# A change to a kernel

A Trainium2 kernel in raw Bass. Each change is traced through the code before it is run; then its result is given, and at the end why.

## The inputs

From the reference program:

~~~python
D_MODEL = 2048
BATCH = 1
SEQ = 512
DEPTH = 1
CHUNK = 64
D_RNN = D_MODEL
LRU_HEADS = 8
LRU_BLOCK = D_RNN // LRU_HEADS
LRU_C = 8.0
CONV_W = 4
D_POOL = D_MODEL // 2
POOL_WINDOWS = (2, 4, 8, 16)
POOL_GROUPS = len(POOL_WINDOWS)
POOL_GW = D_POOL // POOL_GROUPS
N_BRANCH = 2
D_IN = 2 * D_RNN + D_POOL + N_BRANCH * D_MODEL
D_FF = 5632
FFN_CONV_W = 3
N_ADA = 6
EPS = 1e-6
kernel_name = "hybrid_rglru_pool_streaming_trunk"
_drawn_inputs = setup_inputs
def setup_inputs(seed: int = 0) -> dict:
    key = jax.random.key(seed)
    ks = jax.random.split(key, 32)
    L, D = DEPTH, D_MODEL
    f32 = jnp.float32
    def nrm(k, shape, fan_in, mult=1.0):
        return jax.random.normal(k, shape, f32) * (mult * fan_in ** -0.5)
    def small(k, shape, s=0.02):
        return jax.random.normal(k, shape, f32) * s
    u = jax.random.uniform(ks[10], (L, D_RNN), f32, 0.9, 0.999)
    sig = u ** (1.0 / LRU_C)
    lam = jnp.log(sig) - jnp.log1p(-sig)
    return {
        "x": jax.random.normal(ks[0], (BATCH, SEQ, D), f32),
        "c": jax.random.normal(ks[1], (BATCH, D), f32),
        "ada_w": nrm(ks[2], (L, D, N_ADA * D), D, 0.5),
        "ada_b": small(ks[3], (L, N_ADA * D)),
        "norm_mix_g": 1.0 + small(ks[4], (L, D)),
        "w_in": nrm(ks[5], (L, D, D_IN), D),
        "b_in": small(ks[6], (L, D_IN)),
        "conv_w": nrm(ks[7], (L, CONV_W, D_RNN), CONV_W),
        "conv_b": small(ks[8], (L, D_RNN)),
        "lru_wa": nrm(ks[9], (L, LRU_HEADS, LRU_BLOCK, LRU_BLOCK), LRU_BLOCK),
        "lru_ba": small(ks[11], (L, D_RNN)),
        "lru_wx": nrm(ks[12], (L, LRU_HEADS, LRU_BLOCK, LRU_BLOCK), LRU_BLOCK),
        "lru_bx": small(ks[13], (L, D_RNN)),
        "lru_lambda": lam,
        "pool_w": nrm(ks[14], (L, POOL_GROUPS, POOL_GW, POOL_GW), POOL_GW),
        "pool_b": small(ks[15], (L, D_POOL)),
        "pool_scale": 1.0 + small(ks[16], (L, D_POOL), 0.1),
        "proj_a": nrm(ks[17], (L, D_RNN, D), D_RNN),
        "proj_b": nrm(ks[18], (L, D_POOL, D), D_POOL),
        "w_out": nrm(ks[19], (L, D, D), D),
        "norm_ffn_g": 1.0 + small(ks[20], (L, D)),
        "w_up": nrm(ks[21], (L, D, 2 * D_FF), D),
        "ffn_conv_w": nrm(ks[22], (L, FFN_CONV_W, 2 * D_FF), FFN_CONV_W),
        "ffn_conv_b": small(ks[23], (L, 2 * D_FF)),
        "w_down": nrm(ks[24], (L, D_FF, D), D_FF),
        "final_g": 1.0 + small(ks[25], (D,)),
    }
def setup_inputs(seed=0):
    import zlib
    import numpy as np
    out = dict(_drawn_inputs(seed))
    spreads = {}
    factors = {'norm_mix_g': 8.0,
     'b_in': 4.934,
     'conv_b': 4.944,
     'lru_wa': 2.674,
     'lru_ba': 45.294,
     'lru_bx': 21.689,
     'pool_b': 22.136,
     'pool_scale': 3.803,
     'norm_ffn_g': 8.0,
     'ffn_conv_b': 8.0,
     'final_g': 2.718}
    for name, (base, spread) in spreads.items():
        noise = np.random.default_rng([zlib.crc32(name.encode()), seed]).standard_normal(out[name].shape)
        drawn = base * np.exp(spread * noise) if base else spread * noise
        out[name] = jnp.asarray(drawn.astype(out[name].dtype))
    for name, factor in factors.items():
        out[name] = (out[name] * factor).astype(out[name].dtype)
    return out
~~~

## The kernel

This version passes the check below. Parts that the changes do not touch are left out, as marked.

~~~python
import concourse.bass as bass
from concourse import mybir
from contextlib import ExitStack
F32 = mybir.dt.float32
F32R = mybir.dt.float32r
ALU = mybir.AluOpType
ACT = mybir.ActivationFunctionType
P = 128
KB = 1024
QT = 4
UC = 256
EPS = 1e-6
LRU_C = 8.0
WINDOWS = (2, 4, 8, 16)
PAD = 16
# ... lines 16 to 21 stand in the diff
        self.sem, self.n, self.i, self.per = sem, 0, None, 0
    def done(self, instruction):
        self.n += 1
        instruction.then_inc(self.sem, 1)
    def wait(self, engine):
        engine.wait_ge(self.sem, self.n if self.i is None else self.i * self.per + self.n)
    def loop(self, i, per):
        self.i, self.per, self.first = i, per, self.n
# ... lines 30 to 33 left out
def trunk_kernel(nc, x, c, ada_w, ada_b, norm_mix_g, w_in, b_in, conv_w, conv_b, lru_wa, lru_ba, lru_wx,
                 lru_bx, lru_lambda, pool_w, pool_b, pool_scale, proj_a, proj_b, w_out, norm_ffn_g, w_up,
                 ffn_conv_w, ffn_conv_b, w_down, final_g, out):
    S, D = x.shape[1], x.shape[2]
    NT = D // P
    ST = S // P
    NQ = NT // QT
    DF = w_down.shape[1]
    GROUPS = DF // P // QT
    HEADS = lru_wa.shape[1]
    TAPS = conv_w.shape[1]
    PAIRS = NT // 2
    PT = pool_b.shape[1] // P
# ... lines 47 to 49 left out
    U_GB0 = U_P3 + NQ
    U_PW = U_GB0 + NQ
    U_GB1 = U_PW + 2
    U_B = U_GB1 + NQ
    B_SEG = 6
    B_TURNS = 3
    EARLY = 2
    R_BLOCK = EARLY + 2 * B_TURNS
# ... lines 58 to 60 left out
    R_HEADS = 4
    R_TURNS = HEADS // R_HEADS
    U_M = U_R + R_SEG * HEADS
    U_O = U_M + 8 * PAIRS
    U_F = U_O + 4 * PAIRS
    U_L = U_F + 16
    F_SEG = 24
    U_D = U_L + F_SEG * (GROUPS - 1)
# ... lines 69 to 73 left out
    pa_v, pb_v, ada_v = rows(proj_a[0]), rows(proj_b[0]), rows(ada_w[0])
# ... lines 75 to 79 left out
    resid_spill = nc.dram_tensor("resid_spill", (P, NT, S), F32, kind="Internal").ap()
# ... lines 81 to 90 left out
    NP = len(packs)
    place, pack_rows, param_loads = {}, [], []
    for n, pack in enumerate(packs):
        at = 0
# ... lines 95 to 102 left out
    with ctx:
        def sem(name):
            return ctx.enter_context(nc.semaphore(name))
        base = -(-nc.sbuf_base // 64) * 64
        top = [0]
        def at(name, shape, dt, offset):
            size = 4
            for n in shape[1:]:
                size *= n
            top[0] = max(top[0], offset + size)
            return nc.alloc_sbuf_tensor_at(name, shape, dt, offset=base + offset)
# ... lines 114 to 116 left out
        col_hi = at("col_hi", [P, NT, S], F32R, A)
        col_lo = at("col_lo", [P, NT, S], F32R, A + 32 * KB)
# ... lines 119 to 127 left out
        yb_hi = at("yb_hi", [P, PT, S], F32R, B)
        yb_lo = at("yb_lo", [P, PT, S], F32R, B + 16 * KB)
        pool_hi = at("pool_hi", [P, PT, S], F32R, B2)
        pool_lo = at("pool_lo", [P, PT, S], F32R, B2 + 16 * KB)
        resid = at("resid", [P, NT, S], F32, B)
        u_hi = at("u_hi", [P, QT, S], F32R, B2)
        u_lo = at("u_lo", [P, QT, S], F32R, B2 + 8 * KB)
        sq = at("sq", [P, 2, S], F32, B2 + 16 * KB)
        sq_sum = at("sq_sum", [P, S], F32, B2 + 20 * KB)
# ... lines 137 to 164 left out
        K = W + (RAW + 2 * SPLIT) * UNIT
        par = at("par", [P, NP * P], F32, K)
        mod = at("mod", [P, 6 * NT], F32, K + 4 * NP * P)
        K2 = K + 4 * NP * P + 24 * NT
        ident = at("ident", [P, P], F32, K2)
        ones = at("ones", [P, P], F32, K2 + 512)
        K3 = K2 + 1024
        names = ["cact", "gain1", "gain2", "lam_abs", "lam_neg", "sig_l", "ser_s", "ser_s2", "ser_p", "rate", "neg_rate"]
        small = {n: at(n, [P, NT], F32, K3 + 4 * NT * k) for k, n in enumerate(names)}
        row_sq = at("row_sq", [P, ST], F32, K3 + 4 * NT * len(names))
        row_rstd = at("row_rstd", [P, ST], F32, K3 + 4 * NT * len(names) + 32)
# ... lines 176 to 182 stand in the diff
        assert base + top[0] <= nc.sbuf_usable_end, (base + top[0], nc.sbuf_usable_end)
        ps = ctx.enter_context(nc.psum_tensor("ps", [P, 8, S], F32))
        def col(name, t, n=1):
# ... lines 186 to 189 left out
            return tensor[:, t:t + n] if isinstance(t, int) else tensor[:, bass.ds(t, n)]
        SH1, SC1, GT1, SH2, SC2, GT2 = (k * NT for k in range(6))
        w_loaded = [sem(f"w_loaded{k}") for k in range(RAW)]
# ... lines 193 to 199 stand in the diff
        std_rows, rstd_spread = sem("std_rows"), sem("rstd_spread")
        x_turned, xT_ready, xn_ready = sem("x_turned"), sem("xT_ready"), sem("xn_ready")
        mac0, reduced0, mod0_ready, gain1_ready = sem("mac0"), sem("reduced0"), sem("mod0_ready"), sem("gain1_ready")
        h_ready, h_hi, h_lo = sem("h_ready"), sem("h_hi"), sem("h_lo")
        spilled = sem("spilled")
        z_ready, pool_f, pool_hi_ready, pool_lo_ready = sem("z_ready"), sem("pool_f"), sem("pool_hi_ready"), sem("pool_lo_ready")
        yb_f, yb_hi_ready, yb_lo_ready = sem("yb_f"), sem("yb_hi_ready"), sem("yb_lo_ready")
        gate_ready, pb_made = sem("gate_ready"), sem("pb_made")
        mac, reduced, mod_ready = sem("mac"), sem("reduced"), sem("mod_ready")
        rate_in, lam_sig, rate_ready = sem("rate_in"), sem("lam_sig"), sem("rate_ready")
        r_ready, tanh_ready = sem("r_ready"), sem("tanh_ready")
        xr_ready, xr_hi_ready, xr_lo_ready = sem("xr_ready"), sem("xr_hi_ready"), sem("xr_lo_ready")
        gates_ready, decay_ready, decay_sq = sem("gates_ready"), sem("decay_ready"), sem("decay_sq")
# ... lines 213 to 219 stand in the diff
        uf_ready, u_hi_ready, u_lo_ready, down_added = sem("uf_ready"), sem("u_hi_ready"), sem("u_lo_ready"), sem("down_added")
        scaled_ready, turned, rows_ready = sem("scaled_ready"), sem("turned"), sem("rows_ready")
        sum3, var3, std3, rstd3 = sem("sum3"), sem("var3"), sem("std3"), sem("rstd3")
        rows_act, rows_dve, out_stored = sem("rows_act"), sem("rows_dve"), sem("out_stored")
        steps_v = sem("steps_v")
        first_blocks = [b for q in range(NQ) for b in (SC1 // QT + q, SH1 // QT + q)]
        LATER = GT1 // QT
        CH = NT // CHUNK
# ... lines 228 to 231 left out
        split_due = {QC * (q + 1) + k: 3 * q + 2 + r for q in range(NQ - 1) for r, k in enumerate(SPLIT_AFTER)}
        h_lo_due = {QC * (q + 1) + H_LO_AFTER: q for q in range(NQ - 1)}
        B_FEED = (0, 1, 2, 3)
        R_FEED = (0, 1, 2, 4)
# ... lines 236 to 242 stand in the diff
            return sum(k % RAW == u % RAW and k <= u for k in LRU_UNITS), 1
        def win_of(p):
            return (win_a, win_b)[p % 2]
        def span(start, n):
            return slice(start, start + n) if isinstance(start, int) else bass.ds(start, n)
        block = ctx.enter_context(nc.Block())
        @block.sync
        def _(sp):
            def load(u, src, i=None, n=0, dst=None):
                if i is not None:
                    sp.wait_ge(lo_made, i * n + (u - RAW + 1))
                elif u >= RAW:
                    sp.wait_ge(lo_made, u - RAW + 1)
# ... lines 256 to 304 left out
            with sp.Fori(0, R_TURNS) as i:
                for head in range(R_HEADS):
                    for k in range(R_SEG):
                        u, n = U_R + head * R_SEG + k, R_SEG * R_HEADS
                        tile = i * (2 * R_HEADS) + 2 * head
                        if k == 6:
                            rows_of = bass.ds(sp.snap(tile), 2)
                            load(u, wa_v[:, rows_of, :], i, n, w_raw[:, u % RAW, 0:2])
                            sp.dma_start(w_raw[:, u % RAW, 2:4], wx_v[:, rows_of, :]).then_inc(w_loaded[u % RAW], 16)
                        else:
                            load(u, win(tile, k) if k < 4 else win(tile + GT, k - 4 if k < 6 else k - 5), i, n)
            with sp.Fori(0, PAIRS) as i:
                for k in range(8):
                    load(U_M + k, win(i * 2 + GA, k) if k < 4 else
                         pa_v[:, (k - 4) * QT:(k - 3) * QT, bass.ds(sp.snap(i * UC), UC)], i, 8)
            def out_unit(k, d):
                return wout_v[:, k * QT:(k + 1) * QT, span(at_reg(d * UC), UC)]
            for k in range(4):
# ... lines 323 to 330 stand in the diff
                    for k in range(4):
                        load(U_O + 8 + half * 4 + k, out_unit(k, i * 2 + (half + 2)), i, 8)
            def up(q, g, p):
                return wup_v[:, q * QT:(q + 1) * QT, span(at_reg(g * (QT * P) + ((p // 2) * UC + (p % 2) * DF)), UC)]
# ... lines 335 to 350 left out
        def _(pool):
# ... lines 352 to 357 left out
            pool.wait_ge(rstd_ready, 1)
            for t in range(NT):
                pool.tensor_tensor(xn[:, t], xT[:, t], rstd_bc[:], ALU.mult).then_inc(xn_ready, 1)
# ... lines 361 to 365 left out
            for g, win_ in enumerate(WINDOWS):
                for t in range(win_ - 1):
                    last = pool.memset(count_fix[:, g, :, t:t + 1], win_ / (t + 1.0))
            last.then_inc(pads_ready, 1)
# ... lines 370 to 381 stand in the diff
                        pe.matmul(o, wh, hi(k), start=start and a == 0, stop=False)
                        pe.matmul(o, wh, lo(k), start=False, stop=False)
                        mm = pe.matmul(o, wl, hi(k), start=False, stop=stop and a == len(ks) - 1)
                if last:
                    mm.then_inc(unit_done, 1)
            def banks(b):
                return [ps[:, b], ps[:, b + 1]]
            def tiles(hi, lo, q):
                return (lambda k: hi[:, q * QT + k]), (lambda k: lo[:, q * QT + k])
            def over_model(u, b, hi, lo, i=None, n=0, nq=NQ, qs=None):
                for q in range(nq) if qs is None else qs:
                    products(u + q, banks(b), *tiles(hi, lo, q), start=q == 0, stop=q == nq - 1, i=i, n=n)
            pe.wait_ge(const_ready, 3)
            pe.wait_ge(params_in, 16 * len(param_loads))
            for n in range(NP):
                r = pack_rows[n]
                mm = pe.transpose(ps[:, 6 + n // 4, (n % 4) * P:(n % 4) * P + r], pack_in[0:r, n], ident[0:r, 0:r])
            mm.then_inc(par_turned, 1)
            for s in range(ST):
                pe.wait_ge(x_in[s], 16)
            for t in range(NT):
                if t >= 4:
                    pe.wait_ge(xT_ready, t - 3)
# ... lines 405 to 410 stand in the diff
                    mm = pe.matmul(ps[:, 7, b * QT + m:b * QT + m + 1], ada_acc0[:, b % 2, m * P:(m + 1) * P],
                                   ones[:, 0:1], start=True, stop=True)
                mm.then_inc(reduced0, 1)
            def reduce(seg, bank, i=None, segs=0):
                pe.wait_ge(mac, NT * (seg + 1) if i is None else i * (segs * NT) + NT * (seg + 1))
                for m in range(QT):
                    mm = pe.matmul(ps[:, bank, m:m + 1], ada_acc[:, m * P:(m + 1) * P], ones[:, 0:1], start=True, stop=True)
# ... lines 418 to 426 stand in the diff
                pe.wait_ge(h_lo, q + 1)
                for p in range(3):
                    products(3 * q + p, banks(2 * p), *tiles(col_hi, col_lo, q), start=q == 0, stop=q == NQ - 1)
                    if q < NQ - 1 and p != 1:
                        reduce0(2 * q + 2 + p // 2)
            pe.wait_ge(mod0_ready, 2 * NQ)
# ... lines 433 to 438 left out
            for g, b in enumerate((2, 4, 6, 0)):
                if g == 3:
                    pe.wait_ge(gate_ready, 1)
                products(U_PW + g // 2, banks(b), (lambda k, g=g: pool_hi[:, 2 * g + k]),
                         (lambda k, g=g: pool_lo[:, 2 * g + k]), ks=range(2), slot_of=[2 * (g % 2), 2 * (g % 2) + 1],
                         last=g % 2 == 1, wait=g % 2 == 0)
# ... lines 445 to 473 stand in the diff
            for q in range(NQ):
                pe.wait_ge(mg_lo, 2 * (q + 1))
                over_model(U_O, 0, col_hi, col_lo, qs=(q,))
            over_model(U_O + 4, 2, col_hi, col_lo)
# ... lines 478 to 488 stand in the diff
                    base_ = 0 if i is not None else 8 * (GROUPS - 1)
                    pe.wait_ge(down_added, base_ + d - 1 if i is None else i * 8 + (d - 1))
                products(u + d, banks(4 + 2 * (d % 2)), lambda k: u_hi[:, k], lambda k: u_lo[:, k], i=i, n=F_SEG)
            with pe.Fori(0, GROUPS - 1) as i:
                over_model(U_L, 0, col_hi, col_lo, i, F_SEG)
                pe.wait_ge(u_lo_ready, i * 2 + 2)
# ... lines 495 to 499 left out
            def turn(d):
                pe.wait_ge(scaled_ready, d + 1)
                if d >= 2:
                    pe.wait_ge(rows_ready, d - 1)
                for s in range(ST):
                    for m in range(2):
# ... lines 506 to 523 stand in the diff
                need = 16 * (u // RAW + 1 + extra)
                act.wait_ge(w_loaded[u % RAW], need if i is None else i * (16 * (n // RAW + extra_n)) + need)
                if u >= SPLIT:
                    act.wait_ge(unit_done, u - 1 if i is None else i * n + (u - 1))
                act.activation(w_hi[:, u % SPLIT], w_raw[:, u % RAW], ACT.Copy).then_inc(hi_made, 1)
# ... lines 529 to 542 stand in the diff
                a_.then_inc(sem_, 1)
            act.wait_ge(par_ready, 1)
            act.activation(small["cact"][:], col("c", 0, NT), ACT.Sigmoid).then_inc(sig_c, 1)
            for s in range(ST):
# ... lines 547 to 552 left out
            act.activation(row_rstd[:], row_rstd[:], ACT.Sqrt).then_inc(std_rows, 1)
# ... lines 554 to 580 left out
                split(9 + p + 2)
                pool_in(p, 2 * p)
            def position(u, extra=0):
# ... lines 584 to 590 stand in the diff
            for u in range(U_GB0, U_PW):
                position(u)
            act.wait_ge(rate_in, 1)
            act.activation(small["sig_l"][:], small["lam_abs"][:], ACT.Sigmoid, scale=-1.0).then_inc(lam_sig, 1)
            biased([gate_b[:, 0, m] for m in range(2)], 0, ACT.Sigmoid, "b_in", GB, gate_ready)
            for k in range(2):
                position(U_PW + k)
                for g in (2 * k, 2 * k + 1):
                    act.wait_ge(yb_f, g + 1)
                    act.activation(yb_hi[:, 2 * g:2 * g + 2], ybf[:], ACT.Copy).then_inc(yb_hi_ready, 1)
# ... lines 601 to 603 left out
            def store_pb(j, i=None):
                start = 2 * j if i is None else act.snap(i * 4 + 2 * j)
                act.wait_ge(pb_made, j + 1 if i is None else i * 2 + (j + 1))
                act.dma_start(pool_spill[:, span(start, 2)], pbf[:]).then_inc(spilled, 16)
            with act.Fori(0, B_TURNS) as i:
                for half in range(2):
                    for k in range(B_SEG):
                        split(U_B + half * B_SEG + k + 2, i, 2 * B_SEG)
# ... lines 612 to 618 stand in the diff
            for k in range(4):
                split(U_B2 + k + 2)
                if k % 2:
                    store_pb(2 * B_TURNS + k // 2)
            with act.Fori(0, R_TURNS) as i:
                n = R_SEG * R_HEADS
                for head in range(R_HEADS):
                    seg, tile = R_BLOCK + head, i * (2 * R_HEADS) + 2 * head
                    nth = i * R_HEADS + (head + 1)
                    for k in range(R_SEG):
# ... lines 629 to 635 stand in the diff
                            act.activation(xr_hi[:], xr[:], ACT.Copy).then_inc(xr_hi_ready, 1)
                        if k == 6:
                            biased([decay[:, m] for m in range(2)], 4, ACT.Sigmoid, "ba", tile, r_ready)
                            biased([inp[:, m] for m in range(2)], 6, ACT.Sigmoid, "bx", tile, gates_ready)
                            act.wait_ge(gates_ready, nth)
# ... lines 641 to 679 left out
            with act.Fori(0, 3) as i:
                for half in range(2):
                    for k in range(4):
                        split(U_O + 8 + half * 4 + k + 2, i, 8, TWO)
# ... lines 684 to 690 stand in the diff
                               scale=small["gain2"][:, t:t + 1]).then_inc(h2_ready, 1)
                act.wait_ge(h2_ready, t + 1)
                act.activation(col_hi[:, t], h2f[:, t % QT], ACT.Copy).then_inc(h2_hi, 1)
            def conv_post(pair, b, nth, i, g4):
                buf = conv_l if pair % 2 else conv_a
                if pair >= 2:
                    act.wait_ge(u_lo_ready if pair % 2 else silu_ready, 1 if i is None else i * 2 + 3)
# ... lines 698 to 752 left out
        def _(v):
            own = Steps(steps_v)
# ... lines 755 to 761 left out
            for n in range(NP):
                last = v.tensor_copy(par[:, n * P:n * P + pack_rows[n]], ps[:, 6 + n // 4, (n % 4) * P:(n % 4) * P + pack_rows[n]])
# ... lines 764 to 767 left out
            cact = small["cact"]
            v.tensor_tensor(cact[:], cact[:], col("c", 0, NT), ALU.mult).then_inc(cact_ready, 1)
            v.wait_ge(cact_ready, 1)
            def mac_chunk0(n):
# ... lines 772 to 776 left out
                for r in range(CHUNK):
                    t = k * CHUNK + r
                    w = ada_stage0[:, n % STAGE0, r]
                    if t == 0:
                        v.tensor_scalar(acc, w, cact[:, 0:1], None, ALU.mult).then_inc(mac0, 1)
                    else:
                        v.wait_ge(mac0, NT * b + t)
                        v.scalar_tensor_tensor(acc, w, cact[:, t:t + 1], acc, ALU.mult, ALU.add).then_inc(mac0, 1)
            def mod0(b):
                v.wait_ge(reduced0, b + 1)
                t = first_blocks[b] * QT
                if b % 2 == 0:
                    own.done(v.tensor_tensor(mod[:, t:t + QT], ps[:, 7, b * QT:(b + 1) * QT], col("ada_b", t, QT), ALU.add))
                    own.wait(v)
                    k = t - SC1
                    v.scalar_tensor_tensor(small["gain1"][:, k:k + QT], mod[:, t:t + QT], 1.0, col("g_mix", k, QT),
                                           ALU.add, ALU.mult).then_inc(mod0_ready, 1)
# ... lines 794 to 799 stand in the diff
            for n in range(QC * NQ):
                mac_chunk0(n)
                if n == 7:
                    v.wait_ge(sq_rows, ST)
# ... lines 804 to 814 stand in the diff
                if n == SPLIT_FIRST:
                    split(0)
                    split(1)
                if n % CH == 2 and n > CH:
# ... lines 819 to 828 left out
            def pool_windows(p):
# ... lines 830 to 833 left out
                for r in range(p + 1):
# ... lines 835 to 837 left out
                    own.wait(v)
                    src, step = dst, 2 * step
                own.done(v.tensor_tensor(src[:, :, PAD:2 * PAD], src[:, :, PAD:2 * PAD], count_fix[:, p], ALU.mult))
                own.wait(v)
                assert src is win_of(p)
                v.scalar_tensor_tensor(src[:, :, PAD:], src[:, :, PAD:], 1.0 / WINDOWS[p], z[:, :, PAD:], ALU.mult,
# ... lines 844 to 863 stand in the diff
                v.wait_ge(reduced, seg + 1 if i is None else i * segs + (seg + 1))
                v.tensor_tensor(mod[:, span(t, QT)], ps[:, bank, 0:QT], col("ada_b", tb, QT), ALU.add).then_inc(mod_ready, 1)
            def position(u):
# ... lines 867 to 875 stand in the diff
            for u in range(U_P3, U_GB0):
                position(u)
            pool_windows(3)
            sm = small
            def step_(ins):
                own.done(ins)
                own.wait(v)
# ... lines 883 to 899 left out
            for k in range(2):
                position(U_PW + k)
                for g in (2 * k, 2 * k + 1):
                    if g:
                        v.wait_ge(yb_lo_ready, g)
                    for m in range(2):
                        last = v.tensor_scalar(ybf[:, m], ps[:, (2, 4, 6, 0)[g] + m], col("pool_b", 2 * g + m),
                                               col("pool_s", 2 * g + m), ALU.add, ALU.mult)
                    last.then_inc(yb_f, 1)
# ... lines 909 to 912 left out
            def share_b(j, i=None, b=4):
                v.wait_ge(gate_ready, j + 1 if i is None else i * 2 + (j + 1))
                v.wait_ge(spilled, 16 * (j + 1) if i is None else i * 32 + 16 * (j + 1))
                v.tensor_tensor(pbf[:], ps[:, b:b + 2], gate_b[:, j % 2], ALU.mult).then_inc(pb_made, 1)
            with v.Fori(0, B_TURNS) as i:
                for half in range(2):
                    for k in range(B_SEG):
# ... lines 920 to 929 stand in the diff
                    share_b(2 * B_TURNS + k // 2, b=(4, 2)[k // 2])
            with v.Fori(0, R_TURNS) as i:
                n = R_SEG * R_HEADS
                own.loop(i, R_HEADS * (TAPS - 1 + 3))
                for head in range(R_HEADS):
                    seg, tile = R_BLOCK + head, i * (2 * R_HEADS) + 2 * head
# ... lines 936 to 943 stand in the diff
                                w_at = tile + (TAPS - 1 - tap) * NT
                                for m in range(2):
                                    src = z[:, m, PAD - tap:PAD + S - tap]
                                    if tap == 0:
                                        last = v.tensor_scalar(xr[:, m], src, col("conv_w", w_at + m), col("conv_b", tile + m),
                                                               ALU.mult, ALU.add)
                                    else:
                                        last = v.scalar_tensor_tensor(xr[:, m], src, col("conv_w", w_at + m), xr[:, m],
# ... lines 952 to 954 left out
                            last.then_inc(xr_ready, 1)
                            v.wait_ge(xr_hi_ready, nth)
                            low(xr_lo[:], xr[:], xr_hi[:], xr_lo_ready)
                        if k == 6:
                            v.wait_ge(gates_ready, nth)
                            step_(v.tensor_tensor(inp[:], inp[:], xr[:], ALU.mult))
                        if k == 7:
# ... lines 962 to 968 stand in the diff
                            for m in range(2):
                                last = v.tensor_tensor_scan(z[:, m, PAD:], decay[:, m], inp[:, m], 0.0, ALU.mult, ALU.add)
                            step_(last)
                            v.wait_ge(gelu_ready, nth)
                            v.tensor_tensor(gelu[:], z[:, :, PAD:], gelu[:], ALU.mult).then_inc(ya_f, 1)
                            v.wait_ge(ya_hi_ready, nth)
# ... lines 975 to 980 stand in the diff
                for k in range(8):
                    split(U_M + k + 2, i, 8)
                    if k == 7:
                        v.wait_ge(gate_ready, i + (PAIRS + 1))
# ... lines 985 to 998 left out
            def add_out(d, b, i=None):
                tile = 2 * d if i is None else i * 4 + 2 * d
                for m in range(2):
                    r = resid[:, 2 * d + m] if i is None else resid[:, bass.ds(v.snap(tile + m), 1)].rearrange("p a s -> p (a s)")
                    last = v.scalar_tensor_tensor(r, ps[:, b + m], cols(mod, tile + (GT1 + m)), r, ALU.mult, ALU.add)
                last.then_inc(x2_ready, 1)
# ... lines 1005 to 1007 left out
            for k in range(8):
                if k < 3:
                    merge_lo(2 * k + 2)
                    merge_lo(2 * k + 3)
                if k == 3:
# ... lines 1013 to 1020 stand in the diff
                    for k in range(4):
                        split(U_O + 8 + half * 4 + k + 2, i, 8)
                        if k == 3:
# ... lines 1024 to 1032 stand in the diff
                v.tensor_tensor(h2f[:, t % QT], resid[:, t], rstd_bc[:], ALU.mult).then_inc(xn2_ready, 1)
            def h2_low(t):
                v.wait_ge(h2_hi, t + 1)
                low(col_lo[:, t], h2f[:, t % QT], col_hi[:, t], h2_lo)
            def conv_taps(pair, b, nth, g4):
                buf = conv_l if pair % 2 else conv_a
                v.wait_ge(tap_ready, nth)
                for tap in (1, 2):
                    for m in range(2):
                        tile = (2 * (pair // 2) + m + (pair % 2) * (DF // P)) + g4
                        last = v.scalar_tensor_tensor(buf[:, m, tap:], ps[:, b + m, 0:S - tap],
# ... lines 1044 to 1047 left out
                last.then_inc(conv_ready, 1)
            def make_u(pair, nth_conv, nth_silu, nth):
                k = pair // 2
                v.wait_ge(conv_ready, nth_conv)
                v.wait_ge(silu_ready, nth_silu)
# ... lines 1053 to 1067 stand in the diff
                    xn2(k + QT)
                    h2_low(k + QT)
                split(U_F + k + 2)
# ... lines 1071 to 1075 left out
            with v.Fori(0, GROUPS - 1) as i:
# ... lines 1077 to 1086 left out
                own.end(GROUPS - 1)
            step_(v.memset(sq_sum[:], 0.0))
            for d in range(8):
# ... lines 1090 to 1096 stand in the diff
            v.wait_ge(std3, 1)
            v.reciprocal(row_rstd[:], row_rstd[:]).then_inc(rstd3, 1)
            v.wait_ge(rstd3, 1)
            for s in range(0, ST, 2):
                v.tensor_scalar(rows_out[:, s], rows_out[:, s], row_rstd[:, s:s + 1], None, ALU.mult).then_inc(rows_dve, 1)
_INS = ['x', 'c', 'ada_w', 'ada_b', 'norm_mix_g', 'w_in', 'b_in', 'conv_w', 'conv_b', 'lru_wa', 'lru_ba', 'lru_wx',
# ... lines 1103 to 1123 left out
~~~

## The check

Each version is built for the chip and then run in the instruction-level simulator with its race detector on. The run must end, and the outputs must be finite and agree with the reference within bounds. A version can fail by a data race, a semaphore race, a deadlock, NaN or inf, wrong values, a read of memory that it has not written, or a refusal by the build. The simulator fills memory that was never written with NaN and refuses most reads of bytes that still belong to an earlier tile.

## Change 1, to the kernel above

~~~diff
--- before.py
+++ after.py
@@ -16,6 +16,7 @@
 RAW, SPLIT = 4, 2
 STAGE0 = 7
 CHUNK = 2
+STAGE = 4
 MC = 512
 class Steps:
     def __init__(self, sem):
@@ -176,7 +177,7 @@
         K4 = K3 + 4 * NT * len(names) + 64
         ada_acc = at("ada_acc", [P, MC], F32, K4)
         rstd_bc = at("rstd_bc", [P, S], F32, K4)
-        ada_stage = at("ada_stage", [P, 2, CHUNK, MC], F32, K4 + 4 * MC)
+        ada_stage = at("ada_stage", [P, STAGE, MC], F32, K4 + 4 * MC)
         rstd_wide = at("rstd_wide", [P, ST, P], F32, K4 + 4 * MC)
         gate_a = at("gate_a", [P, 2, S], F32, K4 + 4 * MC)
         pb_in = at("pb_in", [P, 2, S], F32, K4 + 4 * MC + PAIR)
@@ -193,7 +194,7 @@
         hi_made, lo_made, unit_done = sem("hi_made"), sem("lo_made"), sem("unit_done")
         params_in, x_in = sem("params_in"), [sem(f"x_in{s}") for s in range(ST)]
         ada0_in = [sem(f"ada0_in{k}") for k in range(STAGE0)]
-        ada_in = [sem(f"ada_in{k}") for k in range(2)]
+        ada_in = [sem(f"ada_in{k}") for k in range(STAGE)]
         const_ready, pads_ready = sem("const_ready"), sem("pads_ready")
         par_turned, par_ready, sig_c, cact_ready = sem("par_turned"), sem("par_ready"), sem("sig_c"), sem("cact_ready")
         sq_rows, rstd_rows, rstd_cast, rstd_ready = sem("sq_rows"), sem("rstd_rows"), sem("rstd_cast"), sem("rstd_ready")
@@ -213,7 +214,8 @@
         var_ready, root_ready, gelu_ready = sem("var_ready"), sem("root_ready"), sem("gelu_ready")
         ya_f, ya_hi_ready, ya_lo_ready = sem("ya_f"), sem("ya_hi_ready"), sem("ya_lo_ready")
         pb_back, merged_ready, mg_hi, mg_lo = sem("pb_back"), sem("merged_ready"), sem("mg_hi"), sem("mg_lo")
-        resid_in, x2_ready, sq_ready, sq_used = sem("resid_in"), sem("x2_ready"), sem("sq_ready"), sem("sq_used")
+        resid_in = [sem(f"resid_in{q}") for q in range(NQ)]
+        x2_ready, sq_ready, sq_used = sem("x2_ready"), sem("sq_ready"), sem("sq_used")
         sum2, var2, std2, xn2_ready, h2_ready = sem("sum2"), sem("var2"), sem("std2"), sem("xn2_ready"), sem("h2_ready")
         h2_hi, h2_lo = sem("h2_hi"), sem("h2_lo")
         tap_ready, conv_ready, silu_ready = sem("tap_ready"), sem("conv_ready"), sem("silu_ready")
@@ -236,7 +238,6 @@
         R_SUM = (1, 2, 4, 5)
         EARLY_FEED = ((U_P3, U_P3 + 1, U_P3 + 3, U_GB0), (U_GB0 + 2, U_PW + 1, U_GB1, U_GB1 + 1))
         EARLY_SUM = ((U_P3 + 1, U_P3 + 2, U_GB0, U_GB0 + 1), (U_GB0 + 3, U_GB1, U_GB1 + 1, U_GB1 + 2))
-        EARLY_REDUCE = (U_GB0 + 2, U_GB1 + 3)
         LRU_UNITS = [U_R + R_SEG * k + 6 for k in range(R_HEADS)]
         assert sorted(u % RAW for u in LRU_UNITS) == list(range(RAW))
         def lru_extra(u):
@@ -323,8 +324,9 @@
                 load(U_O + k, out_unit(k, 0))
             sp.wait_ge(unit_done, U_O)
             sp.wait_ge(spilled, 16 * (PAIRS + 1))
-            sp.dma_start(resid[:], resid_spill).then_inc(resid_in, 16)
             for k in range(4):
+                cs = slice(k * QT, (k + 1) * QT)
+                sp.dma_start(resid[:, cs], resid_spill[:, cs]).then_inc(resid_in[k], 16)
                 load(U_O + 4 + k, out_unit(k, 1))
             with sp.Fori(0, 3) as i:
                 for half in range(2):
@@ -370,12 +372,17 @@
         @block.tensor
         def _(pe):
             def products(u, outs, hi, lo, ks=range(QT), start=True, stop=True, slot_of=None, last=True, i=None, n=0,
-                         wait=True):
+                         wait=True, tile_ready=None):
                 if wait:
                     pe.wait_ge(lo_made, u + 1 if i is None else i * n + (u + 1))
                 s = u % SPLIT
-                for m, o in enumerate(outs):
-                    for a, k in enumerate(ks):
+                order = [(m, a) for m in range(len(outs)) for a in range(len(ks))]
+                if tile_ready is not None:
+                    order.sort(key=lambda ma: ma[1])
+                for m, a in order:
+                        o, k = outs[m], ks[a]
+                        if tile_ready is not None and m == 0:
+                            pe.wait_ge(tile_ready, k + 1)
                         block_of = k if slot_of is None else slot_of[a]
                         wh = w_hi[:, s, block_of, m * P:(m + 1) * P]
                         wl = w_lo[:, s, block_of, m * P:(m + 1) * P]
@@ -405,6 +412,15 @@
                 for s in range(ST):
                     mm = pe.transpose(ps[:, t % 4, s * P:(s + 1) * P], x_rows[:, s, t * P:(t + 1) * P], ident[:])
                 mm.then_inc(x_turned, 1)
+            def spread(bank):
+                for s in range(ST):
+                    mm = pe.matmul(ps[:, bank, s * P:(s + 1) * P], rstd_wide[:, s], ident[:], start=True, stop=True)
+                mm.then_inc(rstd_spread, 1)
+            def position_sums(pairs, bank, sem_):
+                pe.wait_ge(sq_used, pairs)
+                for s in range(ST):
+                    mm = pe.matmul(ps[:, bank, s:s + 1], sq_sum[:, s * P:(s + 1) * P], ones[:, 0:1], start=True, stop=True)
+                mm.then_inc(sem_, 1)
             def reduce0(b):
                 pe.wait_ge(mac0, NT * (b + 1))
                 for m in range(QT):
@@ -418,9 +434,7 @@
                 mm.then_inc(reduced, 1)
             pe.wait_ge(rstd_cast, 1)
             pe.wait_ge(par_ready, 1)
-            for s in range(ST):
-                mm = pe.matmul(ps[:, 6, s * P:(s + 1) * P], rstd_wide[:, s], ident[:], start=True, stop=True)
-            mm.then_inc(rstd_spread, 1)
+            spread(6)
             reduce0(0)
             reduce0(1)
             for q in range(NQ):
@@ -445,29 +459,30 @@
             pe.wait_ge(yb_f, 1)
             over_model(U_GB1, 2, col_hi, col_lo)
             pe.wait_ge(yb_f, 3)
-            reduce(1, 7)
             with pe.Fori(0, B_TURNS) as i:
                 for half in range(2):
                     u = U_B + half * B_SEG
-                    over_model(u, 4, yb_hi, yb_lo, i, 2 * B_SEG, nq=2)
+                    over_model(u, 4, yb_hi, yb_lo, i, 2 * B_SEG, nq=2, qs=(0,))
+                    reduce(EARLY + half - 1, 7, i, 2)
+                    over_model(u, 4, yb_hi, yb_lo, i, 2 * B_SEG, nq=2, qs=(1,))
                     over_model(u + 2, 0, col_hi, col_lo, i, 2 * B_SEG)
-                    reduce(EARLY + half, 7, i, 2)
             for j in range(2):
                 over_model(U_B2 + 2 * j, (4, 2)[j], yb_hi, yb_lo, nq=2)
             with pe.Fori(0, R_TURNS) as i:
                 n = R_SEG * R_HEADS
                 for head in range(R_HEADS):
                     u, seg = U_R + head * R_SEG, R_BLOCK + head
-                    pe.wait_ge(mod_ready, i * R_HEADS + seg)
-                    over_model(u, 0, col_hi, col_lo, i, n)
+                    over_model(u, 0, col_hi, col_lo, i, n, qs=(0,))
+                    reduce(seg - 1, 4, i, R_HEADS)
+                    over_model(u, 0, col_hi, col_lo, i, n, qs=(1, 2, 3))
                     over_model(u + 4, 2, col_hi, col_lo, i, n, qs=(0, 1))
                     pe.wait_ge(xr_lo_ready, i * R_HEADS + (head + 1))
                     for gate in range(2):
                         products(u + 6, banks(4 + 2 * gate), lambda k: xr_hi[:, k], lambda k: xr_lo[:, k], ks=range(2),
                                  slot_of=[2 * gate, 2 * gate + 1], last=gate == 1, wait=gate == 0, i=i, n=n)
-                    reduce(seg, 0, i, R_HEADS)
                     over_model(u + 5, 2, col_hi, col_lo, i, n, qs=(2, 3))
-            pe.wait_ge(mod_ready, R_BLOCK + HEADS)
+            pe.wait_ge(gates_ready, HEADS)
+            reduce(R_BLOCK + HEADS - 1, 4)
             with pe.Fori(0, PAIRS) as i:
                 over_model(U_M, 0, col_hi, col_lo, i, 8)
                 over_model(U_M + 4, 2, br_hi, br_lo, i, 8)
@@ -478,11 +493,16 @@
             with pe.Fori(0, 3) as i:
                 over_model(U_O + 8, 0, col_hi, col_lo, i, 8)
                 over_model(U_O + 12, 2, col_hi, col_lo, i, 8)
-            pe.wait_ge(sq_used, PAIRS)
-            pe.matmul(ps[:, 4], ones[:], sq_sum[:], start=True, stop=True).then_inc(sum2, 1)
+            position_sums(PAIRS, 4, sum2)
+            pe.wait_ge(rstd_cast, 2)
+            spread(5)
             for q in range(NQ):
-                pe.wait_ge(h2_lo, QT * (q + 1))
                 for p in range(4):
+                    if q == 0 and p == 0:
+                        products(U_F, banks(0), *tiles(col_hi, col_lo, 0), stop=False, tile_ready=h2_lo)
+                        continue
+                    if p == 0:
+                        pe.wait_ge(h2_lo, QT * (q + 1))
                     products(U_F + 4 * q + p, banks(2 * p), *tiles(col_hi, col_lo, q), start=q == 0, stop=q == NQ - 1)
             def down(u, d, i=None):
                 if d >= 2:
@@ -506,18 +526,17 @@
                         o = ps[:, 2 * (d % 2) + s // 2, (s % 2) * UC + m * P:(s % 2) * UC + (m + 1) * P]
                         mm = pe.transpose(o, scaled[:, d % 2, m, s * P:(s + 1) * P], ident[:])
                 mm.then_inc(turned, 1)
-            pe.wait_ge(u_lo_ready, 2 * GROUPS)
-            for d in range(8):
+            for half in range(2):
+                pe.wait_ge(u_lo_ready, 2 * GROUPS - 1 + half)
+                for d in range(2):
+                    products(U_D + d, banks((4, 2)[d]), lambda k: u_hi[:, k], lambda k: u_lo[:, k],
+                             ks=range(2 * half, 2 * half + 2), start=half == 0, stop=half == 1, last=half == 1)
+            for d in range(2, 8):
                 down(U_D, d)
-                if d >= 2:
-                    turn(d - 2)
+                turn(d - 2)
             turn(6)
             turn(7)
-            pe.wait_ge(sq_used, 2 * PAIRS)
-            pe.wait_ge(rows_ready, 8)
-            for s in range(ST):
-                mm = pe.matmul(ps[:, 0, s:s + 1], sq_sum[:, s * P:(s + 1) * P], ones[:, 0:1], start=True, stop=True)
-            mm.then_inc(sum3, 1)
+            position_sums(2 * PAIRS, 4, sum3)
         @block.scalar
         def _(act):
             def split(u, i=None, n=0, extra=0, extra_n=0):
@@ -529,14 +548,13 @@
             def split_range(us, extra=0):
                 for u in us:
                     split(u, extra=extra)
-            def feed(seg, first, i=None, segs=0):
-                for c_ in (first, first + 1):
-                    if seg or first:
-                        done = NT * seg + CHUNK * (c_ - 1)
+            def feed(seg, quarter, i=None, segs=0):
+                for t in range(STAGE * quarter, STAGE * (quarter + 1)):
+                    start = (LATER + seg) * MC if i is None else act.snap(i * (segs * MC) + (LATER + seg) * MC)
+                    if seg or quarter:
+                        done = NT * seg + t - STAGE + 1
                         act.wait_ge(mac, done if i is None else i * (segs * NT) + done)
-                    start = (LATER + seg) * MC if i is None else act.snap(i * (segs * MC) + (LATER + seg) * MC)
-                    act.dma_start(ada_stage[:, c_ % 2], ada_v[:, c_ * CHUNK:(c_ + 1) * CHUNK, span(start, MC)]
-                                  ).then_inc(ada_in[c_ % 2], 16)
+                    act.dma_start(ada_stage[:, t % STAGE], ada_v[:, t, span(start, MC)]).then_inc(ada_in[t % STAGE], 16)
             def biased(outs, b, func, name, tile, sem_, count=2):
                 for m in range(count):
                     a_ = act.activation(outs[m], ps[:, b + m], func, bias=col(name, tile + m), scale=1.0)
@@ -584,7 +602,7 @@
                 split(u + 2)
                 for seg in range(EARLY):
                     if u in EARLY_FEED[seg]:
-                        feed(seg, 2 * EARLY_FEED[seg].index(u))
+                        feed(seg, EARLY_FEED[seg].index(u))
             for u in range(U_P3, U_GB0):
                 position(u)
             pool_in(3, 6)
@@ -612,7 +630,7 @@
                         if k == 2:
                             store_pb(half, i)
                         if k in B_FEED:
-                            feed(EARLY + half, 2 * B_FEED.index(k), i, 2)
+                            feed(EARLY + half, B_FEED.index(k), i, 2)
                         if k == 5:
                             biased([gate_b[:, half, m] for m in range(2)], 0, ACT.Sigmoid, "b_in",
                                    i * 4 + (2 * half + GB + 4), gate_ready)
@@ -629,7 +647,7 @@
                         u = U_R + head * R_SEG + k + 2
                         split(u, i, n, *lru_extra(u))
                         if k in R_FEED:
-                            feed(seg, 2 * R_FEED.index(k), i, R_HEADS)
+                            feed(seg, R_FEED.index(k), i, R_HEADS)
                         if k == 3:
                             biased([z[:, m, PAD:] for m in range(2)], 0, ACT.Identity, "b_in", tile, z_ready)
                             act.wait_ge(xr_ready, nth)
@@ -684,7 +702,7 @@
                         if k == 3:
                             squares(half + 2, i)
             act.wait_ge(var2, 1)
-            act.activation(rstd_bc[:], rstd_bc[:], ACT.Sqrt).then_inc(std2, 1)
+            act.activation(row_rstd[:], row_rstd[:], ACT.Sqrt).then_inc(std2, 1)
             def h2_tile(t):
                 act.wait_ge(xn2_ready, t + 1)
                 act.activation(h2f[:, t % QT], h2f[:, t % QT], ACT.Identity, bias=mod[:, SH2 + t:SH2 + t + 1],
@@ -794,6 +812,12 @@
                 else:
                     v.tensor_tensor(mod[:, t:t + QT], ps[:, 7, b * QT:(b + 1) * QT], col("ada_b", t, QT), ALU.add
                                     ).then_inc(mod0_ready, 1)
+            def widen_rstd():
+                own.done(v.reciprocal(row_rstd[:], row_rstd[:]))
+                own.wait(v)
+                for s in range(ST):
+                    last = v.tensor_scalar(rstd_wide[:, s], ones[:], row_rstd[:, s:s + 1], None, ALU.mult)
+                last.then_inc(rstd_cast, 1)
             def h_low(q):
                 v.wait_ge(h_hi, q + 1)
                 low(col_lo[:, QT * q:QT * (q + 1)], xn[:, QT * q:QT * (q + 1)], col_hi[:, QT * q:QT * (q + 1)], h_lo)
@@ -804,11 +828,7 @@
                     v.tensor_scalar(row_rstd[:], row_sq[:], 1.0 / D, EPS, ALU.mult, ALU.add).then_inc(rstd_rows, 1)
                 if n == 9:
                     v.wait_ge(std_rows, 1)
-                    own.done(v.reciprocal(row_rstd[:], row_rstd[:]))
-                    own.wait(v)
-                    for s in range(ST):
-                        last = v.tensor_scalar(rstd_wide[:, s], ones[:], row_rstd[:, s:s + 1], None, ALU.mult)
-                    last.then_inc(rstd_cast, 1)
+                    widen_rstd()
                 if n == 11:
                     v.wait_ge(rstd_spread, 1)
                     v.tensor_copy(rstd_bc[:], ps[:, 6]).then_inc(rstd_ready, 1)
@@ -844,20 +864,18 @@
                                        ALU.subtract).then_inc(pool_f, 1)
                 v.wait_ge(pool_hi_ready, p + 1)
                 low(pool_lo[:, 2 * p:2 * p + 2], src[:, :, PAD:], pool_hi[:, 2 * p:2 * p + 2], pool_lo_ready)
-            def macs(seg, first, i=None, segs=0):
-                for c_ in (first, first + 1):
-                    need = 16 * (CH // 2 * seg + c_ // 2 + 1)
-                    v.wait_ge(ada_in[c_ % 2], need if i is None else i * (16 * (CH // 2) * segs) + need)
-                    for r in range(CHUNK):
-                        t = c_ * CHUNK + r
-                        w = ada_stage[:, c_ % 2, r]
-                        if t == 0:
-                            v.tensor_scalar(ada_acc[:], w, cact[:, 0:1], None, ALU.mult).then_inc(mac, 1)
-                        else:
-                            so_far = NT * seg + t
-                            v.wait_ge(mac, so_far if i is None else i * (segs * NT) + so_far)
-                            v.scalar_tensor_tensor(ada_acc[:], w, cact[:, t:t + 1], ada_acc[:], ALU.mult, ALU.add
-                                                   ).then_inc(mac, 1)
+            def macs(seg, quarter, i=None, segs=0):
+                for t in range(STAGE * quarter, STAGE * (quarter + 1)):
+                    need = 16 * (NT // STAGE * seg + quarter + 1)
+                    v.wait_ge(ada_in[t % STAGE], need if i is None else i * (16 * (NT // STAGE) * segs) + need)
+                    w = ada_stage[:, t % STAGE]
+                    if t == 0:
+                        v.tensor_scalar(ada_acc[:], w, cact[:, 0:1], None, ALU.mult).then_inc(mac, 1)
+                    else:
+                        so_far = NT * seg + t
+                        v.wait_ge(mac, so_far if i is None else i * (segs * NT) + so_far)
+                        v.scalar_tensor_tensor(ada_acc[:], w, cact[:, t:t + 1], ada_acc[:], ALU.mult, ALU.add
+                                               ).then_inc(mac, 1)
             def modulation(seg, bank, i=None, segs=0):
                 t = (LATER + seg) * QT if i is None else v.snap(i * (segs * QT) + (LATER + seg) * QT)
                 tb = (LATER + seg) * QT if i is None else i * (segs * QT) + (LATER + seg) * QT
@@ -867,9 +885,9 @@
                 split(u + 2)
                 for seg in range(EARLY):
                     if u in EARLY_SUM[seg]:
-                        macs(seg, 2 * EARLY_SUM[seg].index(u))
-                    if u == EARLY_REDUCE[seg]:
-                        modulation(seg, 7)
+                        macs(seg, EARLY_SUM[seg].index(u))
+                if u == U_GB0 + 2:
+                    modulation(0, 7)
             for p in range(3):
                 split(9 + p + 2)
                 pool_windows(p)
@@ -920,10 +938,9 @@
                         split(U_B + half * B_SEG + k + 2, i, 2 * B_SEG)
                         if k == 1:
                             share_b(half, i)
+                            modulation(EARLY + half - 1, 7, i, 2)
                         if k - 1 in B_FEED:
-                            macs(EARLY + half, 2 * B_FEED.index(k - 1), i, 2)
-                        if k == 5:
-                            modulation(EARLY + half, 7, i, 2)
+                            macs(EARLY + half, B_FEED.index(k - 1), i, 2)
             for k in range(4):
                 split(U_B2 + k + 2)
                 if k % 2:
@@ -936,8 +953,10 @@
                     nth = i * R_HEADS + (head + 1)
                     for k in range(R_SEG):
                         split(U_R + head * R_SEG + k + 2, i, n)
+                        if k == 1:
+                            modulation(seg - 1, 4, i, R_HEADS)
                         if k in R_SUM:
-                            macs(seg, 2 * R_SUM.index(k), i, R_HEADS)
+                            macs(seg, R_SUM.index(k), i, R_HEADS)
                         if k == 3:
                             v.wait_ge(z_ready, i * R_HEADS + (head + 1 + len(WINDOWS)))
                             for tap in range(TAPS):
@@ -962,7 +981,6 @@
                             v.wait_ge(decay_sq, nth)
                             v.scalar_tensor_tensor(tanh_q[:], z[:, :, PAD:], 1.0, tanh_q[:], ALU.add, ALU.mult
                                                    ).then_inc(var_ready, 1)
-                            modulation(seg, 0, i, R_HEADS)
                         if k == 8:
                             v.wait_ge(root_ready, nth)
                             step_(v.tensor_tensor(inp[:], inp[:], tanh_q[:], ALU.mult))
@@ -975,6 +993,8 @@
                             ts = bass.ds(v.snap(tile), 2)
                             low(br_lo[:, ts], gelu[:], br_hi[:, ts], ya_lo_ready)
                 own.end(R_TURNS)
+            modulation(R_BLOCK + HEADS - 1, 4)
+            v.wait_ge(mod_ready, R_BLOCK + HEADS)
             step_(v.scalar_tensor_tensor(sm["gain2"][:], mod[:, SC2:SC2 + NT], 1.0, col("g_ffn", 0, NT), ALU.add, ALU.mult))
             with v.Fori(0, PAIRS) as i:
                 own.loop(i, 1)
@@ -1013,8 +1033,10 @@
                     step_(v.memset(sq_sum[:], 0.0))
                 split(U_O + k + 2)
                 if k % 4 == 3:
-                    v.wait_ge(resid_in, 16)
+                    v.wait_ge(resid_in[0], 16)
                     add_out(k // 4, 2 * (k // 4))
+            for q in range(1, NQ):
+                v.wait_ge(resid_in[q], 16)
             with v.Fori(0, 3) as i:
                 own.loop(i, 2)
                 for half in range(2):
@@ -1024,9 +1046,12 @@
                             add_out(half + 2, 2 * half, i)
                 own.end(3)
             v.wait_ge(sum2, 1)
-            v.tensor_scalar(rstd_bc[:], ps[:, 4], 1.0 / D, EPS, ALU.mult, ALU.add).then_inc(var2, 1)
+            v.tensor_scalar(row_rstd[:], ps[:, 4, 0:ST], 1.0 / D, EPS, ALU.mult, ALU.add).then_inc(var2, 1)
             v.wait_ge(std2, 1)
-            step_(v.reciprocal(rstd_bc[:], rstd_bc[:]))
+            widen_rstd()
+            v.wait_ge(rstd_spread, 2)
+            v.tensor_copy(rstd_bc[:], ps[:, 5]).then_inc(rstd_ready, 1)
+            v.wait_ge(rstd_ready, 2)
             def xn2(t):
                 if t >= QT:
                     v.wait_ge(h2_lo, t - QT + 1)
@@ -1053,15 +1078,17 @@
                 v.tensor_tensor(conv_l[:], silu_a[:, k], conv_l[:], ALU.mult).then_inc(uf_ready, 1)
                 v.wait_ge(u_hi_ready, nth)
                 low(u_lo[:, 2 * k:2 * k + 2], conv_l[:], u_hi[:, 2 * k:2 * k + 2], u_lo_ready)
-            def add_down(d):
+            def add_down(d, b=None):
+                b = 4 + 2 * (d % 2) if b is None else b
                 for m in range(2):
                     t = 2 * d + m
-                    last = v.scalar_tensor_tensor(resid[:, t], ps[:, 4 + 2 * (d % 2) + m], mod[:, GT2 + t:GT2 + t + 1],
+                    last = v.scalar_tensor_tensor(resid[:, t], ps[:, b + m], mod[:, GT2 + t:GT2 + t + 1],
                                                   resid[:, t], ALU.mult, ALU.add)
                 last.then_inc(down_added, 1)
+            xn2(0)
             for t in range(QT):
-                xn2(t)
-            for t in range(QT):
+                if t + 1 < QT:
+                    xn2(t + 1)
                 h2_low(t)
             for k in range(16):
                 if k + QT < NT:
@@ -1090,7 +1117,7 @@
                 if U_D + d + 2 < UNITS:
                     split(U_D + d + 2)
                 v.wait_ge(unit_done, U_D + d + 1)
-                add_down(d)
+                add_down(d, 2 if d == 1 else None)
                 add_squares(PAIRS + d + 1)
             v.wait_ge(sum3, 1)
             v.tensor_scalar(row_rstd[:], ps[:, 0, 0:ST], 1.0 / D, EPS, ALU.mult, ALU.add).then_inc(var3, 1)
~~~

### Trace

1. The diff in order, without judgement.
 - `STAGE = 4`. `ada_stage` changes from `[P,2,CHUNK,MC]` to `[P,STAGE,MC]`. `ada_in` becomes four semaphores.
 - `resid_in` becomes NQ semaphores. `EARLY_REDUCE` goes. The residual load is cut into four DMAs.
 - `products` gains `tile_ready` and a sorted order. `spread(bank)` and `position_sums(pairs, bank, sem_)` are new on the tensor engine.
 - `reduce` moves one segment late: bank 7 in the B loop, bank 4 in the R loop, and once more after it.
 - The second norm uses `position_sums(PAIRS, 4, sum2)`, then `spread(5)`. The first FFN unit waits tile by tile on `h2_lo`.
 - The last down group: d=0 in banks 4-5 and d=1 in banks 2-3, in two halves. The waits `sq_used` (kept in the helper) and `rows_ready, 8` (removed) stood before the last sums, which move from bank 0 to bank 4.
 - Scalar `feed` works row by row. `std2` works on `row_rstd`. Vector gets `widen_rstd`, new `macs`, moved `modulation`, and `add_down(d, b)`.

2. Staging. NT=16, STAGE=4, MC=512. The old buffer holds 2·2·512·4 = 8192 bytes and the new 4·512·4 = 8192, so the aliases at the same offset keep their distance. `feed` for t=4, seg 0 waits `mac >= 0+4-4+1 = 1`, so row 0 has been consumed. For seg 1, t=0 it waits 13, so row 12 (slot 0) has been consumed. `macs` needs `16*(4*seg + quarter + 1)` on slot t%4: one DMA per slot per quarter gives 16, 32, 48, 64, then 80 for seg 1. Only one DMA per slot is in flight, because the next waits for the `mac` that follows the previous landing. Counts agree.

3. B loop. Does the late reduce read a finished accumulator? At i=0, half 0, `reduce(1, 7, i, 2)` waits `mac >= 32`. EARLY_SUM for seg 1 ends at `U_GB1 + 2`, ahead of the loop. Vector at k=1 runs `modulation(1,...)`, waiting `reduced >= 2`, and only then `macs(2, 0)`, so `ada_acc` is not overwritten early. The tensor engine needs only unit u to reach that reduce, so there is no cycle. At i=2, half 1 it reduces seg 6 (EARLY+1-1=2 plus 4). Seg 7 is left for the first R head, whose `seg - 1` is 7. Bank 7 is disjoint from the open group in banks 4-5, and `yb_f, 3` covers its earlier reader.

4. R loop, bank 4. Can `reduce(seg-1, 4)` overwrite a gate bank still read by scalar? It follows q=0 of the new head, which needs `lo_made` for that unit. With nine units a head, vector makes that split at k=7 of the previous head, after `v.wait_ge(gates_ready, nth)` at k=6. The scalar bank-4 reads precede the gates_ready increments on its FIFO queue. For the first head, `share_b` at bank 4 is k=1 of the B2 loop and the split of U_R is k=2. The gate matmuls into bank 4 follow `xr_lo_ready`, which vector raises after its k=1 modulation. That line orders the read and the rewrite.

5. After the R loop: `gates_ready, HEADS`, then reduce of seg 15 needing mac 256, and vector `modulation(15, 4)` plus `mod_ready, 16`. R_BLOCK is 2+6=8, plus 8 heads, equals 16 increments. Complete.

6. Residual: `add_out` for d=0 and 1 touches tiles 0..3, covered by `resid_in[0]`; later tiles wait on `resid_in[1..3]`. Each semaphore carries one DMA.

7. Second norm. `position_sums` writes four columns of bank 4 and vector reads `ps[:, 4, 0:ST]`. Sqrt on `row_rstd`, then `widen_rstd` raises `rstd_cast` to 2. `spread(5)` raises `rstd_spread` to 2. Vector copies `ps[:, 5]` and waits `rstd_ready, 2`. Every name matches. `rstd_wide` overlays gate and staging bytes whose last readers belong to the merge and the macs, both past. The first FFN unit sorts by a, with `start` at a==0 for both outputs in separate banks. `h2_lo >= k+1` matches one increment per `h2_low`; `xn2(t+1)` before `h2_low(t)` uses four distinct h2f slots. No cycle appears.

8. Last down group. `for half`: wait `u_lo_ready >= 2*GROUPS-1`, then d=0 into bank 4, d=1 into bank 2. Has the conv reader of those banks finished? Pair 1 must be finished for that u half. Which banks pairs 2 and 3 of the last group use, and where conv 2 stands against `make_u(1)`, lie in left-out lines. `conv_post` ties pair 2 only to `silu_ready`, so an order with conv 2 earlier is possible. This stays open. `unit_done` rises only at half 1, in order U_D, U_D+1. `add_down(1, 2)` reads banks 2-3, matching. `down(2)` waits base+1, so bank 4 has been read. `turn(1)` into banks 2-3 waits `scaled_ready, 2`. Assuming scaling follows `add_down(1)`, that is ordered; the scaling code is left out.

9. Final sums. Tensor: `position_sums(2 * PAIRS, 4, sum3)`, writing `ps[:, 4, s:s + 1]`. It waits `sq_used >= 16`. Vector's `add_down(6)` read of bank 4 precedes that, so the write is clean. The reader is the last context line of the diff: `v.wait_ge(sum3, 1)` then `v.tensor_scalar(row_rstd[:], ps[:, 0, 0:ST], 1.0 / D, EPS, ...)`. It reads bank 0, while the sums are in bank 4. The earlier code wrote bank 0, so this reader was left behind.

10. What is in bank 0, columns 0..3? `turn(d)` writes bank `2*(d%2) + s//2`, column `(s%2)*UC + m*P`. For d=6, s=0, m=0 this is bank 0, columns 0..127: the transpose of `scaled[:, 0, 0, 0:P]`, so features of tile 12 at 128 positions. turn(7) writes banks 2 and 3. Thus columns 0..3 hold signed activations, not sums of squares. The read is initialised and ordered behind the writing transposes, since matmuls complete in program order.

11. The arithmetic: value/2048 + 1e-6. Any value below about -0.002 gives a negative result. With 512 signed values of size near 1 or more, about half are negative. The `std3` step takes a square root (its scalar line is left out, but `row_rstd` is inverted after it as in the first norm). The root of a negative number is NaN, the reciprocal keeps it, and `rows_out[:, s]` is multiplied by it.

12. Could a race be met first? Removing `rows_ready, 8` lets vector read bank 0 while the evacuation of d=6 may still read bank 0. The Trainium skill's PSUM page says that two engines reading one bank and quadrant at once also collide. The evacuation lines are left out, and turn(7) only guarantees `rows_ready >= 6`. This overlap depends on timing, and no byte is written by either party.

13. Weighing. The bank mismatch holds on every schedule and yields negative variances, so NaN is expected in the output. The bank-0 read overlap and the early down banks are possible races resting on unseen lines, ranked below. Finite wrong values would need all 512 read values to be above about -0.002. Forecast: NaN from the square root in the final norm.

Verdict before the run: it produces NaN or inf (chance of passing: 3 in 100).

### Result

The version failed with a data race.

~~~text
PsumBankConflict: PSUM bank conflict (core 0): DVE READ(ps) and the earlier Activation READ(ps) both use PSUM bank 0, partitions 0-31, and nothing orders them: the earlier instruction is Activation instruction #1201 and engine DVE is only synchronized with Activation instructions through #1200.
Prior Instruction I-8024 : ACT Activation wait:S[turned]>=7 out=[dt.float32@rows_out_53_set+1536:[[8192, 128], [2048, 4], [1, 256]]] in=[dt.float32@ps_set:[[4096, 128], [1, 1024]], 0, 1, 0] func=ActivationFunctionType.Copy  update:S[rows_ready]++1
Current Instruction I-10717 : DVE TensorScalarPtr wait:S[sum3]>=1 out=[dt.float32@row_rstd_109_set:[[4, 128], [1, 4]]] in=[dt.float32@ps_set:[[4096, 128], [1, 4]], 0.00048828125, 0.000001] op0=AluOpType.mult reverse0=False op1=AluOpType.add reverse1=False apply_transpose=False is_tensor_scalar_addr=False is_scalar_tensor_tensor=False is_tensor_tensor_scan=False negate_second_output=False  update:S[var3]++1
~~~

## Trying a fix

Step 9 found the fault; step 12 named this overlap. DVE I-10717, behind `sum3`, reads bank 0, while Activation #1201 (I-8024, behind `turned` >= 7) still reads it; DVE is synchronized only through #1200. The reader must name bank 4, where `position_sums` writes.

~~~diff
--- before.py
+++ after.py
@@ -1121,5 +1121,5 @@
                 add_squares(PAIRS + d + 1)
             v.wait_ge(sum3, 1)
-            v.tensor_scalar(row_rstd[:], ps[:, 0, 0:ST], 1.0 / D, EPS, ALU.mult, ALU.add).then_inc(var3, 1)
+            v.tensor_scalar(row_rstd[:], ps[:, 4, 0:ST], 1.0 / D, EPS, ALU.mult, ALU.add).then_inc(var3, 1)
             v.wait_ge(std3, 1)
             v.reciprocal(row_rstd[:], row_rstd[:]).then_inc(rstd3, 1)
~~~

The reader now takes the sums, ordered by `sum3`, from bank 4, which the row copies do not read. Dropping `rows_ready, 8` leaves a risk: the vector scaling of `rows_out` needs the last scalar copies finished. The scalar root that raises `std3` likely follows those copies in its queue, which would order them, but its line is left out. A pass is expected. Chance of passing: 90 in 100.

The patched version passed the check.

The message reports that nothing orders the two reads of bank 0; it does not show that Activation "still reads it" when DVE does. The pass confirms that reading bank 4 clears the conflict; the patched version was not run on a chip. The patch cures the fault, adds no wait and keeps the change whole. "The reader must name bank 4" is too strong: sums back in bank 0 behind `rows_ready, 8` restore the old order, but give up part of the change. The forecast's order through `std3` rests on a left-out line, as it says.

## Why change 1 failed

The rule that decides the case is in the Trainium skill's PSUM page: two engines on one bank and quadrant at once collide, reads against reads included, with an error and wrong data. Before the change, `pe.wait_ge(rows_ready, 8)` ahead of the bank-0 sums protected the reader, and `sum3` carried that order to vector.

A chip would be harmed when the reads overlap. Even without overlap, the variance would come from transposed activations (not run).

The trace in hindsight. Steps 9 to 12 found the stale reader, the removed wait and the count of 6. The words of step 12, "This overlap depends on timing, and no byte is written by either party", describe the two reads rightly, but they are no ground to rank the conflict below NaN. The error is in step 13, which ranks it so and forecasts NaN. The detector reports a missing order, not an observed overlap, and two reads count as a collision. The conflict also arises at the `ps[:, 0, 0:ST]` read itself, before the square root could give NaN.

Step 12 left open which engine evacuates. The printed vector tail, `add_down`, `add_squares`, then `v.wait_ge(sum3, 1)`, shows no evacuation of the turned rows, and Pool cannot read PSUM. That points to scalar, a different engine from the reader.

The suspicion left open in step 8, the early down products in banks 4 and 2, is unchanged in the patched version, which passed, so the check raised nothing there. The NaN of step 11 was not seen in any run.

To carry over. When a PSUM result moves to another bank and a wait goes with it, check every reader of the old bank: a read left behind takes a stale value, and where nothing else orders it against another engine's access to that bank and quadrant, it is also a bank conflict, even if both only read.
